# Moving tile 0's prompt attention one step earlier against the decode attention in the merged schedule of all engines

A Trainium2 kernel in raw Bass, reviewed for correctness before it was run.

## The reference

~~~python
import jax, jax.numpy as jnp
from jax import lax
import numpy as np
D_MODEL = 1024
BATCH = 1
SEQ = 2048
DEPTH = 1
DEC_BATCH = 8
DEC_SEQ = 8
PAST_LEN = 2048
PAGE_SIZE = 128
CONV_DIM = 1024
CONV_WIDTH = 3
N_HEADS = 8
N_KV_HEADS = 2
HEAD_DIM = 128
ATT_DIM = N_HEADS * HEAD_DIM
N_IDX_HEADS = 8
IDX_DIM = 64
TOPK_MAX = 256
Q_BLOCK = 128
EPS = 1e-6
NEG_INF = -1e30
kernel_name = "gated_conv_dsa_parallel_hybrid_step"
def _proj_sizes():
    return (CONV_DIM, CONV_DIM, CONV_DIM, CONV_DIM,
            ATT_DIM, N_KV_HEADS * HEAD_DIM, N_KV_HEADS * HEAD_DIM,
            N_IDX_HEADS * IDX_DIM, IDX_DIM, N_IDX_HEADS, ATT_DIM,
            D_MODEL, D_MODEL)
def _split_proj(p):
    offs = np.cumsum(np.array(_proj_sizes()))[:-1].tolist()
    return jnp.split(p, offs, axis=-1)
def _rms(x, g):
    xf = x.astype(jnp.float32)
    xf = xf * lax.rsqrt(jnp.mean(xf * xf, axis=-1, keepdims=True) + EPS)
    return xf.astype(x.dtype) * g
def _adaln(x, c, norm_g, w_mod, b_mod):
    mod = jax.nn.silu(c) @ w_mod + b_mod
    shift, scale, gate = jnp.split(mod, 3, axis=-1)
    h = _rms(x, norm_g) * (1 + scale[:, None, :]) + shift[:, None, :]
    return h, gate[:, None, :]
def _short_conv(prev, u, conv_w):
    t = u.shape[1]
    buf = jnp.concatenate([prev.astype(u.dtype), u], axis=1)
    y = conv_w[0] * buf[:, 0:t]
    for j in range(1, CONV_WIDTH):
        y = y + conv_w[j] * buf[:, j:j + t]
    return y, buf[:, -(CONV_WIDTH - 1):]
def _index_scores(qi, wi, kidx):
    s = jnp.einsum('btid,bsd->btis', qi.astype(jnp.float32), kidx.astype(jnp.float32)) * (IDX_DIM ** -0.5)
    w = wi.astype(jnp.float32) * (N_IDX_HEADS ** -0.5)
    return jnp.einsum('btis,bti->bts', jax.nn.relu(s), w)
def _sparse_attend(q, k_sel, v_sel, valid):
    b, t = q.shape[:2]
    qg = q.reshape(b, t, N_KV_HEADS, N_HEADS // N_KV_HEADS, HEAD_DIM).astype(jnp.float32)
    logits = jnp.einsum('btkgd,btnkd->btkgn', qg, k_sel.astype(jnp.float32)) * (HEAD_DIM ** -0.5)
    logits = jnp.where(valid[:, :, None, None, :], logits, NEG_INF)
    p = jax.nn.softmax(logits, axis=-1)
    o = jnp.einsum('btkgn,btnkd->btkgd', p, v_sel.astype(jnp.float32))
    return o.reshape(b, t, ATT_DIM).astype(q.dtype)
def _gather_rows(a, idx):
    return jax.vmap(lambda ab, ib: ab[ib])(a, idx)
def _prompt_attention(q, qi, wi, k, v, kidx):
    b, s = q.shape[:2]
    topk = min(TOPK_MAX, s // 4)
    nb = s // Q_BLOCK
    key_pos = jnp.arange(s)
    def blk(args):
        qb, qib, wib, pos = args
        sc = _index_scores(qib, wib, kidx)
        sc = jnp.where(key_pos[None, None, :] <= pos[None, :, None], sc, NEG_INF)
        _, idx = lax.top_k(sc, topk)
        valid = idx <= pos[None, :, None]
        return _sparse_attend(qb, _gather_rows(k, idx), _gather_rows(v, idx), valid)
    def to_blocks(a):
        return jnp.moveaxis(a.reshape((b, nb, Q_BLOCK) + a.shape[2:]), 1, 0)
    out = lax.map(blk, (to_blocks(q), to_blocks(qi), to_blocks(wi),
                        jnp.arange(s).reshape(nb, Q_BLOCK)))
    return jnp.moveaxis(out, 0, 1).reshape(b, s, ATT_DIM)
def _sample_attention(q, qi, wi, k_new, v_new, kidx_new, pool_k, pool_v, pool_kidx, page_table):
    db, t = q.shape[:2]
    n_pages = page_table.shape[1]
    page = pool_k.shape[1]
    past = n_pages * page
    total = past + t
    topk = min(TOPK_MAX, total // 4)
    kidx_past = pool_kidx[page_table].reshape(db, past, IDX_DIM)
    kidx_all = jnp.concatenate([kidx_past.astype(kidx_new.dtype), kidx_new], axis=1)
    qpos = past + jnp.arange(t)
    sc = _index_scores(qi, wi, kidx_all)
    sc = jnp.where(jnp.arange(total)[None, None, :] <= qpos[None, :, None], sc, NEG_INF)
    _, idx = lax.top_k(sc, topk)
    valid = idx <= qpos[None, :, None]
    in_past = idx < past
    pidx = jnp.minimum(idx, past - 1)
    phys = jax.vmap(lambda pt, i: pt[i])(page_table, pidx // page)
    off = pidx % page
    nidx = jnp.clip(idx - past, 0, t - 1)
    def pick(pool, new):
        old = pool[phys, off]
        cur = _gather_rows(new, nidx)
        return jnp.where(in_past[..., None, None], old.astype(new.dtype), cur)
    return _sparse_attend(q, pick(pool_k, k_new), pick(pool_v, v_new), valid)
def _layer(x, c, conv_prev, attend, norm_g, w_mod, b_mod, w_in, conv_w, q_norm, k_norm, w_pa, w_pb, w_out):
    b, t, _ = x.shape
    h, gate = _adaln(x, c, norm_g, w_mod, b_mod)
    (u_h, u_b, u_c, z_a, q, k, v, qi, ki, wi, z_b, g_a, g_b) = _split_proj(h @ w_in)
    q = _rms(q.reshape(b, t, N_HEADS, HEAD_DIM), q_norm)
    k = _rms(k.reshape(b, t, N_KV_HEADS, HEAD_DIM), k_norm)
    v = v.reshape(b, t, N_KV_HEADS, HEAD_DIM)
    qi = qi.reshape(b, t, N_IDX_HEADS, IDX_DIM)
    conv_out, conv_state = _short_conv(conv_prev, u_c * u_h, conv_w)
    branch_a = (u_b * conv_out) * jax.nn.silu(z_a)
    branch_b = attend(q, qi, wi, k, v, ki) * jax.nn.silu(z_b)
    merged = jax.nn.sigmoid(g_a) * (branch_a @ w_pa) + jax.nn.sigmoid(g_b) * (branch_b @ w_pb)
    y = x + gate * (merged @ w_out)
    return y, k, v, ki, conv_state
def setup_inputs(seed: int = 0) -> dict:
    key = jax.random.key(seed)
    ks = jax.random.split(key, 24)
    f32 = jnp.float32
    n_pages = PAST_LEN // PAGE_SIZE
    n_used = DEC_BATCH * n_pages
    n_phys = n_used + max(1, n_used // 4)
    p_cols = int(sum(_proj_sizes()))
    page_table = jax.random.permutation(ks[0], n_phys)[:n_used].reshape(DEC_BATCH, n_pages).astype(jnp.int32)
    nrm = lambda k, shape, s: jax.random.normal(k, shape, f32) * s
    return {
        "x_prompt": nrm(ks[1], (BATCH, SEQ, D_MODEL), 1.0),
        "x_sample": nrm(ks[2], (DEC_BATCH, DEC_SEQ, D_MODEL), 1.0),
        "c_prompt": nrm(ks[3], (BATCH, D_MODEL), 1.0),
        "c_sample": nrm(ks[4], (DEC_BATCH, D_MODEL), 1.0),
        "cache_k": nrm(ks[5], (DEPTH, n_phys, PAGE_SIZE, N_KV_HEADS, HEAD_DIM), 1.0),
        "cache_v": nrm(ks[6], (DEPTH, n_phys, PAGE_SIZE, N_KV_HEADS, HEAD_DIM), 1.0),
        "cache_kidx": nrm(ks[7], (DEPTH, n_phys, PAGE_SIZE, IDX_DIM), 1.0),
        "state_conv": nrm(ks[8], (DEPTH, DEC_BATCH, CONV_WIDTH - 1, CONV_DIM), 1.0),
        "page_table": page_table,
        "norm_g": 1.0 + nrm(ks[9], (DEPTH, D_MODEL), 0.05),
        "w_mod": nrm(ks[10], (DEPTH, D_MODEL, 3 * D_MODEL), 0.5 * D_MODEL ** -0.5),
        "b_mod": nrm(ks[11], (DEPTH, 3 * D_MODEL), 0.02),
        "w_in": nrm(ks[12], (DEPTH, D_MODEL, p_cols), D_MODEL ** -0.5),
        "conv_w": nrm(ks[13], (DEPTH, CONV_WIDTH, CONV_DIM), CONV_WIDTH ** -0.5),
        "q_norm": 1.0 + nrm(ks[14], (DEPTH, HEAD_DIM), 0.05),
        "k_norm": 1.0 + nrm(ks[15], (DEPTH, HEAD_DIM), 0.05),
        "w_proj_a": nrm(ks[16], (DEPTH, CONV_DIM, D_MODEL), CONV_DIM ** -0.5),
        "w_proj_b": nrm(ks[17], (DEPTH, ATT_DIM, D_MODEL), ATT_DIM ** -0.5),
        "w_out": nrm(ks[18], (DEPTH, D_MODEL, D_MODEL), D_MODEL ** -0.5),
    }
def reference(x_prompt, x_sample, c_prompt, c_sample, cache_k, cache_v, cache_kidx, state_conv, page_table,
              norm_g, w_mod, b_mod, w_in, conv_w, q_norm, k_norm, w_proj_a, w_proj_b, w_out):
    yp, ys = x_prompt, x_sample
    kp, vp, kip, cp = [], [], [], []
    kss, vss, kis, css = [], [], [], []
    for l in range(DEPTH):
        wl = (norm_g[l], w_mod[l], b_mod[l], w_in[l], conv_w[l], q_norm[l], k_norm[l],
              w_proj_a[l], w_proj_b[l], w_out[l])
        prev0 = jnp.zeros((yp.shape[0], CONV_WIDTH - 1, CONV_DIM), yp.dtype)
        yp, k1, v1, ki1, c1 = _layer(yp, c_prompt, prev0, _prompt_attention, *wl)
        kp.append(k1); vp.append(v1); kip.append(ki1); cp.append(c1)
        pk, pv, pki = cache_k[l], cache_v[l], cache_kidx[l]
        def attend_s(q, qi, wi, k, v, ki, pk=pk, pv=pv, pki=pki):
            return _sample_attention(q, qi, wi, k, v, ki, pk, pv, pki, page_table)
        ys, k2, v2, ki2, c2 = _layer(ys, c_sample, state_conv[l], attend_s, *wl)
        kss.append(k2); vss.append(v2); kis.append(ki2); css.append(c2)
    return (yp, ys, jnp.stack(kp), jnp.stack(vp), jnp.stack(kip), jnp.stack(cp),
            jnp.stack(kss), jnp.stack(vss), jnp.stack(kis), jnp.stack(css))
_drawn_inputs = setup_inputs
def setup_inputs(seed=0):
    import zlib
    import numpy as np
    out = dict(_drawn_inputs(seed))
    spreads = {}
    factors = {'cache_k': 6.474, 'cache_v': 5.188, 'cache_kidx': 5.534, 'q_norm': 8.0}
    for name, (base, spread) in spreads.items():
        noise = np.random.default_rng([zlib.crc32(name.encode()), seed]).standard_normal(out[name].shape)
        drawn = base * np.exp(spread * noise) if base else spread * noise
        out[name] = __import__('jax').numpy.asarray(drawn.astype(out[name].dtype))
    for name, factor in factors.items():
        out[name] = (out[name] * factor).astype(out[name].dtype)
    return out
~~~

## The kernel before

This version passed the check below.

Parts that the change does not touch are left out, as marked.

~~~python
from contextlib import ExitStack
import numpy as np
import concourse.bass as bass
from concourse import mybir
F32, F32R = mybir.dt.float32, mybir.dt.float32r
BF16, F16 = mybir.dt.bfloat16, mybir.dt.float16
U32, I32 = mybir.dt.uint32, mybir.dt.int32
ALU = mybir.AluOpType
ACT = mybir.ActivationFunctionType
AX_X = mybir.AxisListType.X
P = 128
D = 1024
SEQ = 2048
NSEQ, NNEW = 8, 8
PAGE = 128
NPAGES = 16
PAST = NPAGES * PAGE
RUN = PAST // P
PER_PAGE = PAGE // RUN
HEADS, KV, HD = 8, 2, 128
IH, ID = 8, 64
TOPK = 256
EPS = 1e-6
NEG = -1e30
TILE = 512
TILES = SEQ // TILE
BLOCKS = TILE // P
KC = D // P
NS = NSEQ * NNEW
STEPS = 28
ACT_COPIES = 3
LATE_COPIES = SEQ // (2 * P)
SIZES = [("uh", 1024), ("ub", 1024), ("uc", 1024), ("za", 1024), ("q", 1024), ("k", 256), ("v", 256),
         ("qi", 512), ("ki", 64), ("wi", 8), ("zb", 1024), ("ga", 1024), ("gb", 1024)]
OFFSET = {}
# ... lines 36 to 39 left out
PROJ_A = [("ki", 0)] + [("qi", i) for i in range(IH // 2)] + [("q", h) for h in range(HEADS)] \
    + [("k", h) for h in range(KV)] + [("v", h) for h in range(KV)]
PROJ_B = [(n, f) for f in range(KC) for n in ("uh", "uc", "ub", "za")] \
    + [(n, f) for f in range(KC) for n in ("ga", "pa")] \
    + [("gb", f) for f in range(KC)] + [("zb", f) for f in range(KC)]
OUT_B = [("pb", f) for f in range(KC)]
OUT_Y = [("wo", f) for f in range(KC)]
GEMMS = [(t, n, f) for t in range(TILES) for n, f in PROJ_A + PROJ_B + OUT_B + OUT_Y]
WEIGHTS = len(GEMMS) // TILES
def parts(t):
    return ("P", "S") if t == 0 else ("P",)
PRODUCTS = [(j, p) for j, (t, n, f) in enumerate(GEMMS) for p in parts(t)]
PBANK = {jp: i % 4 for i, jp in enumerate(PRODUCTS)}
# ... lines 53 to 63 left out
def program(nc, ins, outs, plan):
    known = bool(plan)
    ctx = ExitStack()
    def signal(name, by=1):
        return Signal(ctx.enter_context(nc.semaphore(name)), plan.setdefault(name, {}), known, by)
# ... lines 69 to 85 left out
    KT = at("KT", [P, KV, SEQ], F32, rKT)
    V = at("V", [P, SEQ // P, KV * HD], F32, rV)
    KIH = at("KIH", [P, SEQ], F32R, rKH)
    KIL = at("KIL", [P, SEQ], F32R, rKL)
    HTH = at("HTH", [P, KC, TILE], F32R, rH)
    HTL = at("HTL", [P, KC, TILE], F32R, rH + 16384)
    LP = [at("LP0", [P, 2, 2, TILE], F32, rM)] + [at("LP", [P, 2, 2, SEQ], F32, rH)] * (TILES - 1)
    BBH = at("BBH", [P, KC, TILE], F32R, rH)
    BBL = at("BBL", [P, KC, TILE], F32R, rH + 16384)
    WR = [at(f"WR{i}", [P, KC, P], F32, rW + 8192 * i) for i in range(3)]
    WLH = [at(f"WLH{i}", [P, 2, KC, P], F32R, rW + 8192 * i) for i in range(3)]
    WL, WH = ([a[:, part] for a in WLH] for part in range(2))
    XN = at("XN", [P, BLOCKS, D], F32, rB)
    SQ = [at(f"SQ{i}", [P, TILE], F32, rB + 2048 * i) for i in range(2)]
    RS = [at(f"RS{i}", [P, TILE], F32, rB + 2048 * (2 + i)) for i in range(2)]
    QO = [at(f"QO{i}", [P, TILE], F32, rB + 2048 * (4 + i)) for i in range(2)]
    KO = [at(f"KO{i}", [P, BLOCKS, P], F32, a) for i, a in enumerate((rB + 2048 * 6, rB + 24576))]
    KIO = at("KIO", [P, BLOCKS, ID], F32, rB + 2048 * 7)
    AS = at("AS", [P, 4, TILE], F32, rB + 16384)
    QSQ = [at(f"QSQ{i}", [P, TILE], F32, rB + 24576 + 2048 * i) for i in range(4)]
    BAH = at("BAH", [P, KC, TILE], F32R, rB)
    BAL = at("BAL", [P, KC, TILE], F32R, rB + 16384)
    SZB = at("SZB", [P, KC, TILE], F32, rB)
    GB = at("GB", [P, KC, TILE], F32, rB + 16384)
    KLOW = at("KLOW", [P, KV, SEQ], F32R, rKT)
    KHIGH = at("KHIGH", [P, KV, SEQ], F32R, rB + 16384)
    XR = [at(f"XR{i}", [P, BLOCKS, P], F32, rB + 16384 + 2048 * i) for i in range(2)]
    YO = [at(f"YO{i}", [P, BLOCKS, P], F32, rB + 20480 + 2048 * i) for i in range(2)]
    QI = at("QI", [P, IH, TILE], F32R, rM)
    BB = at("BB", [P, HEADS, TILE], F32, rM)
    SC = at("SC", [P, BLOCKS, SEQ], F32, rS)
    MGH = at("MGH", [P, KC, TILE], F32R, rS)
    MGL = at("MGL", [P, KC, TILE], F32R, rS + 16384)
    MW = [at(f"MW{i}", [P, KC, TILE], F32, a) for i, a in enumerate((rS, rS + 16384, rB + 16384, rKT))]
    MCHUNKS = 3 * D // TILE
    MORDER = [0, 2, 1, 3, 4, 5]
    mod_place = lambda q: MORDER.index(q)
    U = own("U", [P, TILE + 2])
    rT = region(5 * 2048)
    T = [at(f"T{i}", [P, TILE], F32, rT + 2048 * i) for i in range(5)]
    QU = [at(f"QU{i}", [P, 2, P], F32, rT + 3 * 2048 + 2048 * i) for i in range(2)]
    QLOW = [at(f"QLOW{i}", [P, 2, P], F32R, rT + 3 * 2048 + 2048 * i) for i in range(2)]
    QHIGH = [at(f"QHIGH{i}", [P, 2, P], F32R, rT + 3 * 2048 + 1024 + 2048 * i) for i in range(2)]
    rJ = region(4224)
    JUNK = at("JUNK", [P, PAST + NS], BF16, rJ)
    RB = [at(f"RB{i}", [P, 256], F32, rJ + 1024 * i) for i in range(2)]
    OB = [at(f"OB{i}", [P, 256], F32, rJ + 2048 + 1024 * i) for i in range(2)]
    rGT = region(2 * TILE)
    GT = at("GT", [P, TILE], F16, rGT)
    BD = own("BD", [P, TILE], F16)
    ident = own("ident", [P, P])
    ones = own("ones", [P, P])
    COL = own("COL", [P, 58])
    MOD = own("MOD", [P, 24, 9])
    AM = own("AM", [P, KC, 9])
    WI = own("WI", [P, BLOCKS, IH])
    RQ = own("RQ", [P, BLOCKS, HEADS])
    HALO = own("HALO", [P, KC, 2])
    SMALL = own("SMALL", [P, 96])
    PFX = own("PFX", [P, TILE])
    MROW = [PFX, T[1]]
    HIN = [[T[3][:, :], T[4][:, :], T[2][:, :], U[:, 0:TILE]]] + [[T[3][:, :], T[4][:, :]]] * (TILES - 1)
# ... lines 148 to 151 left out
    EPSC = small(20, 1)
    LO, HI, MID, CNT, NEED, ABS = (small(24 + 6 * i, 5) for i in range(6))
    PM = small(60, 16).rearrange("p (u h c) -> p u h c", u=2, h=2)
    NM = small(76, 4).rearrange("p (u h) -> p u h", u=2)
    SUM = small(80, 4).rearrange("p (u h) -> p u h", u=2)
    RIN = small(84, 4).rearrange("p (u h) -> p u h", u=2)
    TAKEN = own("TAKEN", [P, 5])
# ... lines 159 to 161 left out
    WIDE = (TILE + NS) // 2
    FIRST = {what: [at(f"{what}0{x}", [P, KC, 2, WIDE], F32R, a + 2 * KC * WIDE * 4 * x) for x in range(2)]
             for what, a in (("H", rH - 4096), ("BA", rB), ("BB", rH - 4096), ("MG", rS - 4096))}
    LATER = {"H": (HTH, HTL), "BA": (BAH, BAL), "BB": (BBH, BBL), "MG": (MGH, MGL)}
# ... lines 166 to 192 left out
    CO = at("CO", [2, D], F32, rM + 12288)
# ... lines 194 to 216 left out
    PT = [[at(f"PT{i}", [P, TILE], F32, rM + 8192 + 2048 * i) for i in range(3)]] + [T[0:3]] * (TILES - 1)
    BBT = [SZB] + [BB] * (TILES - 1)
    ROWS = at("ROWS", [58, P], F32, rT)
    C9 = at("C9", [9, D], F32, rM + 4096)
    ST16 = at("ST16", [2 * NSEQ, D], F32, rM + 8192)
    SCT = at("SCT", [P, KC, 32], F32, rM + 12288)
    TABLE = own("TABLE", [P, NSEQ], I32)
    PIECE = own("PIECE", [P, 1], I32)
    TABLEF = own("TABLEF", [P, NSEQ])
    PIECEF = own("PIECEF", [P, 1])
    ROW = own("ROW", [P, NSEQ], U32)
    QROW = own("QROW", [P, 4, NSEQ], U32)
    QROWF = at("QROWF", [P, 4, NSEQ], F32, rGT)
    PS = ctx.enter_context(nc.psum_tensor("ps", [P, 8, TILE], F32))
    ps = [PS[:, i, :] for i in range(8)]
    def product_of(j, p):
        b = PBANK[j, "P"]
        if GEMMS[j][0]:
            return ps[b][:, :]
        return PS[:, b:b + 2, 0:TILE // 2] if p == "P" else PS[:, b:b + 2, TILE // 2:WIDE]
    RANGE, LOW = ps[7][:, 256:261], ps[7][:, 264:269]
    rows_in = signal("rows_in", 16)
    mw_in = [signal(f"mw_in{i}", 16) for i in range(4)]
    x_in, xs_in = signal("x_in", 16), signal("xs_in", 16)
    biased, conv_t, conv_store, constants_v, xs_mod = (
        signal(n) for n in ("biased", "conv_t", "conv_store", "constants_v", "xs_mod"))
    abs_values = plan.setdefault("abs_values", {})
    PAIRS = range(NSEQ // 2)
    GROUPS = [(e, kv) for e in range(2) for kv in range(KV)]
    PAGE_USES = [("k", 0, 0, 0), ("k", 0, 0, 1)]
    for u in range(NSEQ // 2 + 1):
        for c in range(4):
            after = (u, c + 1) if c < 3 else (u + 1, 0)
            late = (u - 1, c - 1) if c else (u - 2, 3)
            PAGE_USES += [("k", *after, e) for e in range(2) if after[0] in PAIRS]
            PAGE_USES += [("v", *late, e) for e in range(2) if late[0] in PAIRS]
    PAGE_USES += [("v", NSEQ // 2 - 1, 3, e) for e in range(2)]
    LEAD = 5
    use_step = lambda what, u, c, e: 4 * u + c - 1 if what == "k" else 4 * u + c + 5
    PAGE_SLOT, PAGE_AHEAD, PAGE_STEP = [0, 1, 2, 3, 16, 17, 18], [None] * 7, [None] * 7
    turns_end = {x: (-1, None) for x in (*range(6, 12), *range(12, 16))}
    turns_end[0], turns_end[16] = (use_step(*PAGE_USES[0]), 0), (use_step(*PAGE_USES[4]), 4)
    for n in range(7, len(PAGE_USES)):
        step = use_step(*PAGE_USES[n])
        x = min((x for x in turns_end if step < 16 or x not in range(12, 16)), key=lambda x: turns_end[x][0])
        PAGE_SLOT.append(x)
        PAGE_STEP.append(max(turns_end[x][0], PAGE_STEP[-1] or -1))
        PAGE_AHEAD.append(turns_end[x][1])
        turns_end[x] = (step, n)
    page_slot = lambda *use: PAGE_SLOT[PAGE_USES.index(use)]
    def page_free(engine, n):
        what, u, c, e = PAGE_USES[n]
        engine.wait_ge(*(s_kt.at(u, c, 2 * e + 1) if what == "k" else s_pv.at(u, c)))
    key_slot = lambda c, g: 4 * (c % 2) + g
    first_row = lambda e, kv: 64 * e + 32 * kv
    by_slot = lambda row: row.rearrange("t (q i) -> t i q", i=RUN)
    SAMPLE_ITEMS = NSEQ * 4 // 2
    sample_groups = lambda i: [divmod(n, 4) for n in (2 * i, 2 * i + 1)] if 0 <= i < SAMPLE_ITEMS else []
    AFTER_PAGES = range(len(PROJ_A) + len(PROJ_B), len(PROJ_A) + len(PROJ_B) + 3)
    w_in_ = [signal(f"w_in{i}", 16) for i in range(3)]
    w_out = [signal(f"w_out{i}", 16) for i in range(3)]
    q_in = [signal(f"q_in{i}", 16) for i in range(2)]
    ma_in = [signal(f"ma_in{i}", 16) for i in range(2)]
    xr_in = [signal(f"xr_in{i}", 16) for i in range(2)]
    table_in, table_row, piece, kx_dup = signal("table_in", 16), signal("table_row"), signal("piece"), signal("kx_dup")
    kx_in = [signal(f"kx_in{i}", 16) for i in range(2)]
    pg_in = [signal(f"pg_in{i}", 16) for i in range(19)]
    q_out = [signal(f"q_out{i}", 16) for i in range(2)]
    ma_out = [signal(f"ma_out{i}", 16) for i in range(2)]
    y_out = [signal(f"y_out{i}", 16) for i in range(2)]
    k_out, ki_out, v_out, s_out = (signal(n, 16) for n in ("k_out", "ki_out", "v_out", "s_out"))
    constants = signal("constants")
    dve_step, pool_step, act_step = signal("dve_step"), signal("pool_step"), signal("act_step")
    silu_c, prep_t, prep_c = signal("silu_c"), signal("prep_t"), signal("prep_c")
    mod_mm, mod_row, mod_t, mod_ready = signal("mod_mm"), signal("mod_row"), signal("mod_t"), signal("mod_ready")
# ... lines 292 to 319 left out
    q_scratch = nc.dram_tensor("q_scratch", [TILES, P, HEADS, TILE], F32).ap()
    gb_scratch = nc.dram_tensor("gb_scratch", [TILES, KC, P, TILE], F32).ap()
    ma_scratch = nc.dram_tensor("ma_scratch", [TILES, KC, P, TILE], F32).ap()
    w_scratch = nc.dram_tensor("w_scratch", [WEIGHTS, P, 2 * KC * P], F32).ap()
# ... lines 324 to 335 left out
    UNITS = [(b, pr) for b in range(BLOCKS) for pr in range(HEADS // 2)]
    PT_USES = [(t, u, c) for t in range(TILES) for u, (b, pr) in enumerate(UNITS) for c in range((BLOCKS * t + b + 2) // 2)]
    PT_NUMBER = {use: n for n, use in enumerate(PT_USES)}
# ... lines 339 to 342 left out
    acc_bank = lambda t, u: 6 + u % 2 if t else 4
    in_units = lambda k: 0 <= k < len(UNITS)
    p_copied = lambda t, u, c: (p_copy_a if on_act(t, u, c) else p_copy).at(t, u, c)
    def p_free(engine, t, u, c):
# ... lines 347 to 353 left out
    NORMED = {"P": [i for i, (n, f) in enumerate(PROJ_A) if n == "k"],
              "S": [i for i, (n, f) in enumerate(PROJ_A) if n in ("k", "q")]}
    STAGED = {"P": [i for i, (n, f) in enumerate(PROJ_A) if n != "q"], "S": list(range(len(PROJ_A)))}
    STAGES = {"P": 4, "S": 8}
    stage = lambda i, p: (AS if p == "P" else sAS)[:, STAGED[p].index(i) % STAGES[p], :]
    quads = lambda i: [PROJ_A[i][1] // 4] if PROJ_A[i][0] == "q" and PROJ_A[i][1] % 4 == 3 else []
    SHARES = [{"q": 10, "k": 5, "v": 9}.get(n, 0) for n, f in PROJ_A]
# ... lines 361 to 549 left out
    def _(act):
# ... lines 551 to 743 left out
            for b in index_blocks(t):
                if b not in late_blocks(t):
                    block_mask(t, b)
            if t == 0:
                act.wait_ge(*mask.at(t, "S"))
                act.activation(sBIAS[:, :], sSC[:, :], ACT.Copy, scale=-NEG).then_inc(*biased.mark(t, "S"))
        def sample_keys_copy(u, c, g):
            act.wait_ge(*s_kt.at(u, c, g))
            if c >= 2:
                act.wait_ge(*s_qk.at(u, c - 2))
            elif u:
                act.wait_ge(*s_qk.at(u - 1, c + 2))
            elif c == 0:
                for j in range(AFTER_PAGES[0] - 3, AFTER_PAGES[0]):
                    act.wait_ge(*w_out[j % 3].at(j))
                act.wait_ge(*gb_out.at(0, KC - 1))
            act.activation(sKPT[key_slot(c, g)][:, :], ps[bank("s_kt", u, c, g)][:, :], ACT.Copy
                           ).then_inc(*s_kt_act.mark(u, c, g))
        def sample_probabilities(u, c):
            act.wait_ge(*s_row_max.at(u))
            row = sL[(u + 1) % 2][:, c * TILE:(c + 1) * TILE] if c < 4 else sLN[u % 2][:, :]
            act.activation(row, row, ACT.Exp, bias=sNM[:, u % 2:u % 2 + 1],
                           accum_out=sPARTS[u % 2][:, c:c + 1]).then_inc(*s_exp.mark(u, c))
        def sample_turned(u, c):
            act.wait_ge(*s_pt.at(u, c))
            src = ps[bank("s_pt", u, c)]
            if c < 4:
                ins_ = act.activation(sPT[c][:, :, :], src[:, :].rearrange("p (a b) -> p a b", a=4), ACT.Copy)
            else:
                if u == 0:
                    act.wait_ge(*ma_out[0].at(0, KC - 2))
                    act.wait_ge(*ma_out[1].at(0, KC - 1))
                ins_ = act.activation(sPTN[:, :], src[0:NS, 0:P], ACT.Copy)
            ins_.then_inc(*s_pt_copy.mark(u, c))
        def both_attentions():
            sample_keys_copy(0, 0, 0)
            sample_keys_copy(0, 0, 2)
            for s in range(len(UNITS) + LEAD + 2):
                (u, c), after, k = divmod(s, 4), divmod(s + 1, 4), s - LEAD
                if c == 0 and u - 1 in PAIRS:
                    sample_turned(u - 1, 4)
                if in_units(k - 1):
                    copy_p(0, k - 1, 0)
                if u - 1 in PAIRS:
                    sample_turned(u - 1, c)
                if after[0] in PAIRS:
                    sample_keys_copy(*after, 0)
                if in_units(k):
                    exponentials(0, k)
                if s == len(UNITS) + LEAD:
                    act.wait_ge(*s_attn.at(PAIRS[-1]))
                    act.activation(sample_part("BB", 0), sBB[:, :, :].rearrange("p k (e x) -> p k e x", e=2), ACT.Copy
                                   ).then_inc(*bb_high.mark(0, 0, "S"))
                    attn_high(0, [4])
                if in_units(k - 1) and unit_groups(0, k - 1) > 1:
                    copy_p(0, k - 1, 1)
                if s == len(UNITS) + LEAD:
                    attn_high(0, [5])
                if after[0] in PAIRS:
                    sample_keys_copy(*after, 2)
                if k >= 0 and in_units(k + 2):
                    query_high(0, k + 2)
                if c == 3 and u in PAIRS:
                    sample_probabilities(u, 4)
                    sample_probabilities(u, 0)
                elif c < 3 and u - 1 in PAIRS:
                    sample_probabilities(u - 1, c + 1)
                if s == len(UNITS) + LEAD - 2:
                    split_high(AFTER_PAGES[0])
                if s == len(UNITS) + LEAD - 1:
                    attn_high(0, range(4))
                if s == len(UNITS) + LEAD:
                    split_high(AFTER_PAGES[1])
        def key_high(t, f):
            kv, cols = key_quarter(t, f)
            if f == 0:
                act.wait_ge(*gb_out.at(t, KC - 1))
            act.activation(KHIGH[:, kv, cols], KT[:, kv, cols], ACT.Copy).then_inc(*k_high.mark(t, f))
        def query_high(t, u):
            act.wait_ge(*q_in[u % 2].at(t, u))
            act.activation(QHIGH[u % 2][:, :, :], QU[u % 2][:, :, :], ACT.Copy).then_inc(*q_high.mark(t, u))
        def exponentials(t, u):
            w = width(BLOCKS * t + UNITS[u][0])
            for hh in range(2):
                act.wait_ge(*row_max.at(t, u, hh))
                row = LP[t][:, u % 2, hh, 0:w]
                act.activation(row, row, ACT.Exp, bias=NM[:, u % 2, hh:hh + 1],
                               accum_out=SUM[:, u % 2, hh:hh + 1]).then_inc(*expd.mark(t, u, hh))
        def copy_p(t, u, c):
            n = BLOCKS * t + UNITS[u][0] + 1
            act.wait_ge(*p_t.at(t, u, c))
            if u == 0 and c == 0:
                act.wait_ge(*ma_out[0].at(t, KC - 2))
                act.wait_ge(*ma_out[1].at(t, KC - 1))
            p_free(act, t, u, c)
            m = 256 * min(2, n - 2 * c)
            act.activation(PT[t][p_slot(t, u, c)][:, 0:m], ps[bank("tr", t, u, c)][:, 0:m], ACT.Copy
                           ).then_inc(*p_copy_a.mark(t, u, c))
        def attend(t):
            for u in range(len(UNITS) + 1):
                if u < len(UNITS):
                    exponentials(t, u)
                if u + 2 < len(UNITS):
                    query_high(t, u + 2)
                if u < len(UNITS):
                    for c in range(unit_groups(t, u)):
                        if on_act(t, u, c):
                            copy_p(t, u, c)
                if u == len(UNITS) - 1:
# ... lines 853 to 944 left out
    def _(pe):
# ... lines 946 to 1146 left out
        def both_attentions():
# ... lines 1148 to 1176 left out
                    ins_ = mm(ps[0][r:r + 32, 0:n], query(u, e, kv), sKPT[key_slot(c, g)][:, :] if c < 4 else sKT[:, kv, :],
                              False, True, skip_group_check=True)
                ins_.then_inc(*s_qk.mark(u, c))
                freed[0] = s_logits.at(u, c)
            def turn_probabilities(u, c):
                pe.wait_ge(*s_exp.at(u, c))
                b = turn_bank("s_pt", u, c)
                if c < 4:
                    for i in range(4):
                        ins_ = turn(ps[b][:, i * P:(i + 1) * P], sL[(u + 1) % 2][:, (4 * c + i) * P:(4 * c + i + 1) * P])
                else:
                    ins_ = turn(ps[b][0:NS, 0:P], sLN[u % 2][:, :])
                ins_.then_inc(*s_pt.mark(u, c))
                freed[b] = s_pt_copy.at(u, c)
            def values(u, c, i):
                if i == 0:
                    pe.wait_ge(*s_pt_copy.at(u, c))
                    for e in range(2):
                        pe.wait_ge(*pg_in[page_slot("v", u, c, e)].at("v", u, c, e))
                    if c == 0:
                        claim(7)
                        for e, kv in GROUPS:
                            r = first_row(e, kv)
                            mm(ps[7][r:r + 32, 0:HD], sPTN[:, r:r + 32], sV[:, kv * HD:(kv + 1) * HD], True, True,
                               skip_group_check=True)
                for e, kv in GROUPS:
                    r = first_row(e, kv)
                    ins_ = mm(ps[7][r:r + 32, 0:HD], sPT[c][:, i, r:r + 32],
                              sPG[page_slot("v", u, c, e)][:, i, kv * HD:(kv + 1) * HD], False, True, skip_group_check=True)
                if i == 3:
                    ins_.then_inc(*s_pv.mark(u, c))
            def turn_back(u):
                pe.wait_ge(*s_scaled.at(u))
                turn(ps[7][:, P:2 * P], RB[0][:, 0:P]).then_inc(*s_turned.mark(u))
                freed[7] = s_attn.at(u)
            for g in range(4):
                keys(0, 0, g)
            for s in range(len(UNITS) + LEAD + 1):
                (u, c), after, k = divmod(s, 4), divmod(s + 1, 4), s - LEAD
                late = (u - 1, c - 1) if c else (u - 2, 3)
                if in_units(k):
                    unit_logits(0, k)
                if in_units(k - 2):
                    turn_out(0, k - 2)
                if u in PAIRS:
                    logits(u, c)
                if in_units(k - 1):
                    for hh in range(2):
                        pe.wait_ge(*expd.at(0, k - 1, hh))
                    turn_p(0, k - 1, 0, 3)
                if c == 1 and u - 2 in PAIRS:
                    turn_back(u - 2)
                if u - 1 in PAIRS:
                    if c == 0:
                        turn_probabilities(u - 1, 4)
                    turn_probabilities(u - 1, c)
                for x in range(4):
                    if x == 2 and in_units(k - 1) and unit_groups(0, k - 1) > 1:
                        turn_p(0, k - 1, 1, 3)
                    if after[0] in PAIRS:
                        keys(*after, x)
                    if late[0] in PAIRS:
                        values(*late, x)
                    if x in (0, 3) and in_units(k - 1) and x // 3 < unit_groups(0, k - 1):
                        group_values(0, k - 1, x // 3)
                if c == 1 and u in PAIRS:
                    logits(u, 4)
        ring = {"qk": 0, "tr": 0}
        def turn_p(t, u, c, b=None):
            n = BLOCKS * t + UNITS[u][0] + 1
            if b is None:
                b = 3 + ring["tr"] % 3
                ring["tr"] += 1
            banks["tr", t, u, c] = b
            claim(b)
            for kk in range(min(2, n - 2 * c)):
                for hh in range(2):
                    k = 2 * c + kk
                    ins_ = turn(ps[b][:, (2 * kk + hh) * P:(2 * kk + hh + 1) * P], LP[t][:, u % 2, hh, k * P:(k + 1) * P])
            ins_.then_inc(*p_t.mark(t, u, c))
# ... lines 1257 to 1340 left out
        FIRST_HALF, SECOND_HALF = range(KC // 2), range(KC // 2, KC)
# ... lines 1342 to 1432 left out
    def _(dve):
# ... lines 1434 to 1711 left out
                dve.wait_ge(*s_qk.at(u, c - 2))
            elif u:
                dve.wait_ge(*s_qk.at(u - 1, c + 2))
            elif c == 0:
                for j in range(AFTER_PAGES[0] - 3, AFTER_PAGES[0]):
                    dve.wait_ge(*w_out[j % 3].at(j))
                dve.wait_ge(*gb_out.at(0, KC - 1))
            dve.tensor_copy(sKPT[key_slot(c, g)][:, :], ps[bank("s_kt", u, c, g)][:, :]).then_inc(*s_kt_dve.mark(u, c, g))
        def sample_logits(u, c):
            row = sL[(u + 1) % 2][:, c * TILE:(c + 1) * TILE] if c < 4 else sLN[u % 2][:, :]
            dve.wait_ge(*s_qk.at(u, c))
            dve.tensor_scalar(row, ps[0][:, 0:TILE if c < 4 else NS], 1.0, -3e38, ALU.mult, ALU.max,
                              accum_out=sMAX[u % 2][:, c:c + 1]).then_inc(*s_logits.mark(u, c))
            if c == 3:
                dve.wait_ge(*s_logits.at(u, c))
                dve.tensor_reduce(sNM[:, u % 2:u % 2 + 1], sMAX[u % 2][:, 0:5], AX_X, ALU.max, negate=True).then_inc(*s_row_max.mark(u))
        def sample_scale(u):
            dve.wait_ge(*s_pv.at(u, 3))
            dve.tensor_scalar(RB[0][:, 0:P], ps[7][:, 0:P], sRIN[:, u % 2:u % 2 + 1], None, ALU.mult).then_inc(*s_scaled.mark(u))
        def sample_put(u):
            dve.wait_ge(*s_turned.at(u))
            for kv in range(KV):
                tokens = slice(2 * u * NNEW, 2 * (u + 1) * NNEW)
                ins_ = dve.tensor_tensor(
                    sBB[:, 4 * kv:4 * kv + 4, tokens].rearrange("p g (s t) -> p s g t", s=2),
                    ps[7][:, P:2 * P].rearrange("p (s k g t) -> p s k g t", s=2, k=KV, g=4)[:, :, kv],
                    sSZB[:, 4 * kv:4 * kv + 4, tokens].rearrange("p g (s t) -> p s g t", s=2), ALU.mult)
            ins_.then_inc(*s_attn.mark(u))
        def sample_sum(u):
            dve.wait_ge(*s_exp.at(u, 3))
            link(dve.tensor_reduce(sSUM[:, u % 2:u % 2 + 1], sPARTS[u % 2][:, 0:5], AX_X, ALU.add))
            link(dve.reciprocal(sRIN[:, u % 2:u % 2 + 1], sSUM[:, u % 2:u % 2 + 1]))
        def both_attentions():
            dve.wait_ge(*gate_mul.at(0, KC - 1, "P"))
            dve.wait_ge(*evac.at(len(PROJ_A) + len(PROJ_B) - 1, "S"))
            sample_keys_copy(0, 0, 1)
            sample_keys_copy(0, 0, 3)
            for s in range(len(UNITS) + LEAD + 2):
                (u, c), after, k = divmod(s, 4), divmod(s + 1, 4), s - LEAD
                if c == 2 and u in PAIRS:
                    sample_logits(u, 4)
                if in_units(k):
                    mask_logits(0, k)
                if in_units(k - 2):
                    finish(0, k - 2)
                if u in PAIRS:
                    sample_logits(u, c)
                if c == 1 and u - 2 in PAIRS:
                    sample_put(u - 2)
                if s == len(UNITS) + LEAD:
                    attn_low(0, 1)
                    attn_low(0, 3)
                if in_units(k - 1):
                    unit_sum(0, k - 1)
                if after[0] in PAIRS:
                    sample_keys_copy(*after, 1)
                    sample_keys_copy(*after, 3)
                if in_units(k - 1):
                    scale(0, k - 1)
                if c == 0 and u - 2 in PAIRS:
                    sample_scale(u - 2)
                if c == 3 and u - 1 in PAIRS:
                    sample_sum(u - 1)
            attn_low(0, 5)
            attn_low(0, 7)
        def mask_logits(t, u):
            blk, pr = UNITS[u]
            runs = pieces(width(BLOCKS * t + blk))
            if u >= 2:
                dve.wait_ge(*pv.at(t, u - 2))
            if pr == 0:
                dve.wait_ge(*(biased if blk in index_blocks(t) else causal).at(t, blk))
            for hh in range(2):
                for x, (c, n) in enumerate(runs):
                    dve.wait_ge(*qk.at(t, u, hh, c))
                    ins_ = dve.tensor_tensor_reduce(LP[t][:, u % 2, hh, c:c + n], ps[bank("qk", t, u, hh, c)][:, 0:n],
                                                    scores(t)[:, blk, c:c + n], RQ[:, blk, 2 * pr + hh:2 * pr + hh + 1],
                                                    -3e38, ALU.add, ALU.max, PM[:, u % 2, hh, x:x + 1])
                    ins_.then_inc(*logits.mark(t, u, hh, c))
                dve.wait_ge(*logits.at(t, u, hh, runs[-1][0]))
                dve.tensor_reduce(NM[:, u % 2, hh:hh + 1], PM[:, u % 2, hh, 0:len(runs)], AX_X, ALU.max, negate=True
                                  ).then_inc(*row_max.mark(t, u, hh))
        def scale(t, u):
            dve.wait_ge(*pv.at(t, u))
            for hh in range(2):
                ins_ = dve.tensor_scalar(OB[u % 2][:, hh * HD:(hh + 1) * HD], ps[acc_bank(t, u)][:, hh * HD:(hh + 1) * HD],
                                         RIN[:, u % 2, hh:hh + 1], None, ALU.mult)
# ... lines 1799 to 1929 left out
    def _(pool):
# ... lines 1931 to 1938 left out
        pool.memset(ones[:, :], 1.0).then_inc(*constants.mark("all"))
        def split_low(j):
            if j < WEIGHTS:
                pool.wait_ge(*w_high.at(j))
                pool.tensor_tensor(WL[j % 3][:, :, :], WR[j % 3][:, :, :], WH[j % 3][:, :, :].bitcast(F32), ALU.subtract
                                   ).then_inc(*w_split.mark(j))
        def gather(out, cache, s, sig):
            rows = cache.rearrange("n (c r) d -> (n c) (r d)", c=PER_PAGE)
            pool.indirect_dma_start(out, None, rows, bass.IndirectOffsetOnAxis(ap=ROW[:, s:s + 1], axis=0)).then_inc(*sig)
        def gather_index_keys(s):
            if s == 0:
                pool.wait_ge(*table_row.at())
                pool.wait_ge(*mod_mm.at(MCHUNKS - 1))
            if s >= 2:
                pool.wait_ge(*kx_dup.at(s - 2))
            gather(sKR[s % 2][:, :, :].rearrange("p i d -> p (i d)"), ins["cache_kidx"][0], s, kx_in[s % 2].mark(s))
        def gather_pages(n):
            what, u, c, e = PAGE_USES[n]
            slot = PAGE_SLOT[n]
            if n < 4:
                pool.wait_ge(*kx_t.at(NSEQ - 1, 3))
            elif n == 4:
                pool.wait_ge(*s_score_t.at(4))
            elif n < 7:
                pool.wait_ge(*kx_dup.at(NSEQ - 1))
            elif PAGE_AHEAD[n] is None:
                pool.wait_ge(*product.at(AFTER_PAGES[0] - 1, "S"))
                if slot in range(12, 16):
                    for j in range(AFTER_PAGES[0] - 3, AFTER_PAGES[0]):
                        pool.wait_ge(*w_out[j % 3].at(j))
            else:
                page_free(pool, PAGE_AHEAD[n])
            rows = ins["cache_" + what][0].rearrange("n (c r) h d -> (n c) (r h d)", c=4 * PER_PAGE)
            s = 2 * u + e
            pool.indirect_dma_start(sPG[slot][:, :, :].rearrange("p i d -> p (i d)"), None, rows,
                                    bass.IndirectOffsetOnAxis(ap=QROW[:, c, s:s + 1], axis=0)).then_inc(*pg_in[slot].mark(*PAGE_USES[n]))
        def both_attentions():
            for s in range(-1, len(UNITS) + LEAD + 2):
                for n in range(7, len(PAGE_USES)):
                    if PAGE_STEP[n] == s:
                        gather_pages(n)
                k = s - LEAD
                if k >= 0 and in_units(k + 2):
                    query_low(0, k + 2)
                if s == len(UNITS) + LEAD - 2:
                    split_low(AFTER_PAGES[0])
                if s == len(UNITS) + LEAD - 1:
                    whole_keys(0)
            attn_low(0, 0)
            attn_low(0, 2)
            sample_low(0)
            attn_low(0, 4)
            split_low(AFTER_PAGES[1])
            attn_low(0, 6)
        def h_low(t, k):
            pool.wait_ge(*h_high.at(t, k, "P"))
            pool.tensor_tensor(part(t, "H", 1, k, "P"), paired(t, h_in(t, k)), part(t, "H", 0, k, "P").bitcast(F32), ALU.subtract
                               ).then_inc(*h_ready.mark(t, k, "P"))
        def sample_h_low(h):
            ks = slice(4 * h, 4 * h + 4)
            pool.wait_ge(*h_high.at(0, "S", h))
            pool.tensor_tensor(sample_part("H", 1, ks), T[0][:, 4 * h * NS:4 * (h + 1) * NS].rearrange("p (k e x) -> p k e x", k=4, e=2),
                               sample_part("H", 0, ks).bitcast(F32), ALU.subtract).then_inc(*h_ready.mark(0, "S", h))
        def fill_future(t):
            for b in range(BLOCKS):
                i = BLOCKS * t + b
                row = scores(t)[:, b, 0:width(i)]
                if b in index_blocks(t):
                    pool.wait_ge(dve_step.sem, abs_values[t, b] if known else 1)
                else:
                    link(pool.memset(row, 0.0))
                pool.affine_select(out=row[:, i * P:], in_=row[:, i * P:], compare_op=ALU.is_ge, fill=NEG, base=0,
                                   pattern=[[-1, P]], channel_multiplier=1).then_inc(*causal.mark(t, b))
            if t == 0:
                pool.wait_ge(dve_step.sem, abs_values[t, "S"] if known else 1)
                new = sSC[:, PAST:PAST + NS]
                v = new.rearrange("p (s t) -> p s t", s=NSEQ)
                link(pool.affine_select(out=new, in_=new, compare_op=ALU.is_ge, fill=NEG, base=0, pattern=[[-1, NS]],
                                        channel_multiplier=1))
                pool.affine_select(out=v, in_=v, compare_op=ALU.is_ge, fill=NEG, base=NNEW - 1, pattern=[[NNEW, NSEQ], [0, NNEW]],
                                   channel_multiplier=-1).then_inc(*causal.mark(t, "S"))
            causal.values[t,] = causal.n
        def conv_input(f, j):
            for p in parts(t):
# ... lines 2023 to 2148 left out
_INS = ["x_prompt", "x_sample", "c_prompt", "c_sample", "cache_k", "cache_v", "cache_kidx", "state_conv", "page_table",
        "norm_g", "w_mod", "b_mod", "w_in", "conv_w", "q_norm", "k_norm", "w_proj_a", "w_proj_b", "w_out"]
_OUTS = [("y_prompt", (1, SEQ, D)), ("y_sample", (NSEQ, NNEW, D)), ("k_prompt", (1, 1, SEQ, KV, HD)),
# ... lines 2152 to 2154 left out
def declare(nc, arrays):
    ins = {n: nc.dram_tensor("in_" + n, a.shape, mybir.dt.from_np(a.dtype), kind="ExternalInput").ap() for n, a in arrays.items()}
    outs = {n: nc.dram_tensor("out_" + n, shape, F32, kind="ExternalOutput").ap() for n, shape in _OUTS}
# ... lines 2158 to 2170 left out
~~~

## The change

For tile 0, `both_attentions` interleaves the 16 prompt attention units with the decode-sequence attention, one step at a time on every engine. The change starts the prompt units one step sooner by lowering `LEAD` from 5 to 4. The work tied to the end of the decode attention (last `sample_put`, splitting of the attention output, first output-projection weights, `whole_keys`) stays at its old step through a new constant `LAST_PUT`. The tensor engine's loop leaves the last unit's `turn_out` outside, as before.

~~~diff
--- before.py
+++ after.py
@@ -250,9 +250,10 @@
             late = (u - 1, c - 1) if c else (u - 2, 3)
             PAGE_USES += [("k", *after, e) for e in range(2) if after[0] in PAIRS]
             PAGE_USES += [("v", *late, e) for e in range(2) if late[0] in PAIRS]
     PAGE_USES += [("v", NSEQ // 2 - 1, 3, e) for e in range(2)]
-    LEAD = 5
+    LEAD = 4
+    LAST_PUT = 4 * (NSEQ // 2 + 1) + 1
     use_step = lambda what, u, c, e: 4 * u + c - 1 if what == "k" else 4 * u + c + 5
     PAGE_SLOT, PAGE_AHEAD, PAGE_STEP = [0, 1, 2, 3, 16, 17, 18], [None] * 7, [None] * 7
     turns_end = {x: (-1, None) for x in (*range(6, 12), *range(12, 16))}
     turns_end[0], turns_end[16] = (use_step(*PAGE_USES[0]), 0), (use_step(*PAGE_USES[4]), 4)
@@ -777,9 +778,9 @@
             ins_.then_inc(*s_pt_copy.mark(u, c))
         def both_attentions():
             sample_keys_copy(0, 0, 0)
             sample_keys_copy(0, 0, 2)
-            for s in range(len(UNITS) + LEAD + 2):
+            for s in range(LAST_PUT + 2):
                 (u, c), after, k = divmod(s, 4), divmod(s + 1, 4), s - LEAD
                 if c == 0 and u - 1 in PAIRS:
                     sample_turned(u - 1, 4)
                 if in_units(k - 1):
@@ -789,16 +790,16 @@
                 if after[0] in PAIRS:
                     sample_keys_copy(*after, 0)
                 if in_units(k):
                     exponentials(0, k)
-                if s == len(UNITS) + LEAD:
+                if s == LAST_PUT:
                     act.wait_ge(*s_attn.at(PAIRS[-1]))
                     act.activation(sample_part("BB", 0), sBB[:, :, :].rearrange("p k (e x) -> p k e x", e=2), ACT.Copy
                                    ).then_inc(*bb_high.mark(0, 0, "S"))
                     attn_high(0, [4])
                 if in_units(k - 1) and unit_groups(0, k - 1) > 1:
                     copy_p(0, k - 1, 1)
-                if s == len(UNITS) + LEAD:
+                if s == LAST_PUT:
                     attn_high(0, [5])
                 if after[0] in PAIRS:
                     sample_keys_copy(*after, 2)
                 if k >= 0 and in_units(k + 2):
@@ -807,13 +808,13 @@
                     sample_probabilities(u, 4)
                     sample_probabilities(u, 0)
                 elif c < 3 and u - 1 in PAIRS:
                     sample_probabilities(u - 1, c + 1)
-                if s == len(UNITS) + LEAD - 2:
+                if s == LAST_PUT - 2:
                     split_high(AFTER_PAGES[0])
-                if s == len(UNITS) + LEAD - 1:
+                if s == LAST_PUT - 1:
                     attn_high(0, range(4))
-                if s == len(UNITS) + LEAD:
+                if s == LAST_PUT:
                     split_high(AFTER_PAGES[1])
         def key_high(t, f):
             kv, cols = key_quarter(t, f)
             if f == 0:
@@ -1210,14 +1211,14 @@
                 turn(ps[7][:, P:2 * P], RB[0][:, 0:P]).then_inc(*s_turned.mark(u))
                 freed[7] = s_attn.at(u)
             for g in range(4):
                 keys(0, 0, g)
-            for s in range(len(UNITS) + LEAD + 1):
+            for s in range(LAST_PUT + 1):
                 (u, c), after, k = divmod(s, 4), divmod(s + 1, 4), s - LEAD
                 late = (u - 1, c - 1) if c else (u - 2, 3)
                 if in_units(k):
                     unit_logits(0, k)
-                if in_units(k - 2):
+                if in_units(k - 2) and k - 2 < len(UNITS) - 1:
                     turn_out(0, k - 2)
                 if u in PAIRS:
                     logits(u, c)
                 if in_units(k - 1):
@@ -1745,9 +1746,9 @@
             dve.wait_ge(*gate_mul.at(0, KC - 1, "P"))
             dve.wait_ge(*evac.at(len(PROJ_A) + len(PROJ_B) - 1, "S"))
             sample_keys_copy(0, 0, 1)
             sample_keys_copy(0, 0, 3)
-            for s in range(len(UNITS) + LEAD + 2):
+            for s in range(LAST_PUT + 2):
                 (u, c), after, k = divmod(s, 4), divmod(s + 1, 4), s - LEAD
                 if c == 2 and u in PAIRS:
                     sample_logits(u, 4)
                 if in_units(k):
@@ -1757,9 +1758,9 @@
                 if u in PAIRS:
                     sample_logits(u, c)
                 if c == 1 and u - 2 in PAIRS:
                     sample_put(u - 2)
-                if s == len(UNITS) + LEAD:
+                if s == LAST_PUT:
                     attn_low(0, 1)
                     attn_low(0, 3)
                 if in_units(k - 1):
                     unit_sum(0, k - 1)
@@ -1972,18 +1973,18 @@
             s = 2 * u + e
             pool.indirect_dma_start(sPG[slot][:, :, :].rearrange("p i d -> p (i d)"), None, rows,
                                     bass.IndirectOffsetOnAxis(ap=QROW[:, c, s:s + 1], axis=0)).then_inc(*pg_in[slot].mark(*PAGE_USES[n]))
         def both_attentions():
-            for s in range(-1, len(UNITS) + LEAD + 2):
+            for s in range(-1, LAST_PUT + 2):
                 for n in range(7, len(PAGE_USES)):
                     if PAGE_STEP[n] == s:
                         gather_pages(n)
                 k = s - LEAD
                 if k >= 0 and in_units(k + 2):
                     query_low(0, k + 2)
-                if s == len(UNITS) + LEAD - 2:
+                if s == LAST_PUT - 2:
                     split_low(AFTER_PAGES[0])
-                if s == len(UNITS) + LEAD - 1:
+                if s == LAST_PUT - 1:
                     whole_keys(0)
             attn_low(0, 0)
             attn_low(0, 2)
             sample_low(0)
~~~

## The check

The check is the build for the chip, then a run in the instruction-level simulator with its race detector on. The run must end, and the outputs must be finite and agree with the reference within bounds. The ways it can end:

A. it passes
B. a data race: two accesses to the same memory (SBUF, PSUM or DRAM) that nothing orders, a PSUM bank conflict among them
C. a semaphore race: a wait that different increments can meet, or an increment or clear that is not ordered with a wait and can change what the wait sees
D. deadlock or hang: instructions wait on each other for ever, whether the build finds the cycle, the simulator stops, or the run times out
E. NaN or inf turns up in an output or on the way
F. wrong values: finite, but they differ from the reference by more than the check allows
G. a read of memory that was never written or still holds another tile's data, or an access out of bounds
H. the build refuses the kernel: no space, an operand or instruction that the hardware rules do not allow, or a check of the builder such as low-precision accumulation
I. the chip stops the program with an error

## The review, before the run

**Numbers.** `len(UNITS)` is 4 × 4 = 16. `LAST_PUT = 4 * (NSEQ // 2 + 1) + 1` is 21, the old `len(UNITS) + LEAD`. All loop lengths are unchanged: ACT and DVE run s = 0..22, PE 0..21, Pool -1..22. Decode work stays at its step; only `k = s - LEAD` moves.

**Counts.** Unit logits run at s = 4..19 and `group_values` at 5..20. `scale(0, 15)` moves from DVE step 21 to 20. PE's `k - 2` would now reach 15, and the new guard stops at 14. One `turn_out(0, 15)` therefore still lies after the loop, as in the old version. No signal gains or loses a mark.

**Pages.** `use_step`, `PAGE_SLOT` and `PAGE_STEP` do not use `LEAD`. Working the allocator through puts the last value pages (3,3) in slots 0 and 16, and (3,2) in slots 11 and 6. ACT's `attn_high(0, range(4))` at step 20 may write over dead pages. It follows `copy_p(0, 15, ...)`, whose `p_t` comes from PE step 20, so it is ordered after `values(3, 2, ...)`. Pool's `attn_low` should inherit that order from ACT's high part.

**Queries and keys.** Pool and ACT still prepare unit k + 2 two steps ahead of PE. `whole_keys(0)` stays at step 20, while the last unit logits move to 19. Safe.

**Start.** LP0 is first written at step 4. PE's logits come after the index products that read QI. PT keeps its `ma_out` wait at `u == 0 and c == 0`. A hidden overlap with LP0 is a small risk.

**PSUM.** Bank reuse goes through `claim`/`freed`. Inside a step, the order of PE and DVE does not depend on k mod 4: `unit_logits`, `turn_out`, `logits`, `turn_back` against `mask_logits`, `finish`, `sample_logits`, `sample_put`. It holds as long as both engines do the same items in the same step.

**Least trusted place: DVE step 21.** That pairing breaks here.
- `if in_units(k - 2): finish(0, k - 2)` has no matching guard. Before, k - 2 = 15 came at step 22, after step 21's `sample_put(3)`, `attn_low(0, 1)` and `attn_low(0, 3)`.
- Now k - 2 = 21 - 4 - 2 = 15, so `finish(0, 15)` stands before all three.
- `finish(0, 15)` must wait for `turn_out(0, 15)`, which PE issues only after its loop.

Whether this closes a cycle depends on where PE's hidden tail has that `turn_out`.
- If it comes directly after `both_attentions`, it needs only `scale(0, 15)` from DVE step 20, and the change works.
- If it comes after the `FIRST_HALF` of the first `pb` product, that half needs heads 0..3 in both parts, including DVE's `attn_low(0, 1)` and `attn_low(0, 3)`.
- In tile 0 prompt and decode columns share the matmul layout (`WIDE` = 288 = 256 + 32). The half therefore also needs the decode `bb_high`, which ACT writes after `act.wait_ge(*s_attn.at(PAIRS[-1]))`.
- `s_attn(3)` comes from `sample_put(3)`, now behind `finish(0, 15)`. PE would wait for DVE and ACT, ACT for DVE, and DVE for PE.

Visible signs favour the second layout. `FIRST_HALF`/`SECOND_HALF` exist. The last `turn_out` is kept out of the loop. The old DVE step ran `attn_low` 1 and 3 before `scale(0, 15)`, which makes sense if PE starts the first half before turning unit 15. ACT also prepares heads 0..3 and two weights ahead.

**Numerics, shapes, reads.** No arithmetic, shape or access pattern changes. Every buffer still has its writer first.

Chances: A 29%, B 5%, C 2%, D 60%, E 0.5%, F 1.5%, G 1%, H 0.5%, I 0.5%.

Forecast: D

## The result

The version deadlocked.

~~~text
DeadlockException: Deadlock detected!
simulate(): machine quiescent with 48 timeline(s) still parked — deadlock:
  core 0 I-13043: parked on DeviceAcquire { device: Engine { engine: PE, component: WAIT_STAGE }, role: OTHER, parts: DeviceParts { mask: 65535, mode: 0 } }
  core 0 I-13043: parked on SemWait { wait: SyncWait { sync_type: semaphore, id: 232, ant_name: Some("bb_low_pool"), wait_mode: sem_ge_imm, wait_value: Some(3), wait_reg: None }, receive_overhead_ns: 29 }
  core 0 I-13044: parked on DeviceAcquire { device: Engine { engine: PE, component: WAIT_STAGE }, role: OTHER, parts: DeviceParts { mask: 65535, mode: 0 } }
  core 0 I-13045: parked on DeviceAcquire { device: Engine { engine: PE, component: WAIT_STAGE }, role: OTHER, parts: DeviceParts { mask: 65535, mode: 0 } }
  core 0 I-13046: parked on DeviceAcquire { device: Engine { engine: PE, component: WAIT_STAGE }, role: OTHER, parts: DeviceParts { mask: 65535, mode: 0 } }
  core 0 I-13047: parked on DeviceAcquire { device: Engine { engine: PE, component: WAIT_STAGE }, role: OTHER, parts: DeviceParts { mask: 65535, mode: 0 } }
  core 0 I-13048: parked on DeviceAcquire { device: Engine { engine: PE, component: WAIT_STAGE }, role: OTHER, parts: DeviceParts { mask: 65535, mode: 0 } }
  core 0 I-13050: parked on DeviceAcquire { device: Engine { engine: PE, component: WAIT_STAGE }, role: OTHER, parts: DeviceParts { mask: 65535, mode: 0 } }
  core 0 I-28599: parked on SemWait { wait: SyncWait { sync_type: semaphore, id: 221, ant_name: Some("turned"), wait_mode: sem_ge_imm, wait_value: Some(16), wait_reg: None }, receive_overhead_ns: 7 }
  core 0 I-28601: parked on DeviceAcquire { device: Engine { engine: DVE, component: WAIT_STAGE }, role: OTHER, parts: DeviceParts { mask: 65535, mode: 0 } }
  core 0 I-28602: parked on DeviceAcquire { device: Engine { engine: DVE, component: WAIT_STAGE }, role: OTHER, parts: DeviceParts { mask: 65535, mode: 0 } }
  core 0 I-28604: parked on DeviceAcquire { device: Engine { engine: DVE, component: WAIT_STAGE }, role: OTHER, parts: DeviceParts { mask: 65535, mode: 0 } }
  core 0 I-28606: parked on DeviceAcquire { device: Engine { engine: DVE, component: WAIT_STAGE }, role: OTHER, parts: DeviceParts { mask: 65535, mode: 0 } }
  core 0 I-28608: parked on DeviceAcquire { device: Engine { engine: DVE, component: WAIT_STAGE }, role: OTHER, parts: DeviceParts { mask: 65535, mode: 0 } }
  core 0 I-28610: parked on DeviceAcquire { device: Engine { engine: DVE, component: WAIT_STAGE }, role: OTHER, parts: DeviceParts { mask: 65535, mode: 0 } }
[cut]
~~~

## Why

**The lines.** PE was given a new guard and DVE was not.
- PE: `if in_units(k - 2) and k - 2 < len(UNITS) - 1:` before `turn_out(0, k - 2)`.
- DVE: `if in_units(k - 2):` before `finish(0, k - 2)`, unchanged.

**The arithmetic.** There are 16 units and `LAST_PUT` is 4 × 5 + 1 = 21. With `LEAD = 5`, DVE reached `finish(0, 15)` at s = 22, because 22 - 5 - 2 = 15. With `LEAD = 4` it reaches it at s = 21, because 21 - 4 - 2 = 15. On PE the guard stops the loop's turns at unit 14, so `turn_out(0, 15)` lies after the loop, in lines left out.

**Code order at s = 21.**
- DVE: `finish(0, 15)`, then `sample_put(3)` (u = 5, so u - 2 = 3), then `attn_low(0, 1)` and `attn_low(0, 3)`.
- ACT: `act.wait_ge(*s_attn.at(PAIRS[-1]))`, then the decode part of `BB`, then `attn_high(0, [4])`.
- Pool, after its loop: `attn_low(0, 0)`, `attn_low(0, 2)`, `sample_low(0)`, `attn_low(0, 4)`.
- PE, after its loop: the instruction that waits for `bb_low_pool`, and somewhere behind it `turn_out(0, 15)`.

**The message.** I-28599 is parked on `turned` with `wait_value: Some(16)`; its line names no engine, but the parked DVE instructions follow it in number and `finish` is DVE's. Tile 0 has 16 units, so with one mark per unit this is unit 15's turn. PE is parked on `bb_low_pool` with `wait_value: Some(3)`. PE runs its stream in order and the 16th `turned` mark has not come, so the last turn must stand behind that wait. This places the hidden call.

The third mark of `bb_low_pool` fits Pool's third tail call, `sample_low(0)`. If that call marks another signal, the third would be `attn_low(0, 4)`. Both depend on ACT work that stands behind the `s_attn` wait, assuming `sample_low` waits for the decode high part. The cycle is:
1. PE waits for Pool's low part.
2. Pool waits for ACT's high part.
3. ACT waits for `s_attn` of pair 3, marked by `sample_put(3)`.
4. DVE has `sample_put(3)` behind `finish(0, 15)`, which waits for PE's last turn.

`sample_put(3)` would not have been held by its own input. PE's `turn_back(3)` is inside the loop at s = 21, and its `s_scaled` comes from DVE's step 20.

**Why it passed before.** `finish(0, 15)` stood one step after `sample_put(3)` and the two `attn_low` calls. PE could then get its low parts and reach the turn.

**Smallest repair, not run.** No repair is shown. Put the same bound on DVE, `if in_units(k - 2) and k - 2 < len(UNITS) - 1:`, and call `finish(0, len(UNITS) - 1)` after the loop, before `attn_low(0, 5)`. That restores the old order around `sample_put(3)` and takes the wait for PE's last turn out of its way, which breaks this cycle; whether the version then passes is not shown. Another way, also not run, is to turn unit 15 inside PE's loop and take out the hidden later call. It depends on lines not printed.

**Nothing to do with it.** The `LAST_PUT` replacements keep the value 21. The page schedule does not use `LEAD`.

**Not settled.** The tool's list is cut, so no ACT or Pool wait is printed. The bodies of `sample_low`, `attn_low` and `finish` and PE's tail are left out.

## On a chip

It would hang on a chip too: the waits form a cycle, and the TensorEngine page of the Trainium skill says matmuls stay in program order, with only weight loads pulled ahead. The skill's page on debugging hangs names unsatisfiable semaphore waits as a cause of kernel hangs, which end in an execution timeout. No chip run is shown.

## The review in hindsight

The forecast was right, and the deciding step was to compare the two engines' bounds for the same unit: "`if in_units(k - 2): finish(0, k - 2)` has no matching guard." The review then counted s = 21 and saw that `finish(0, 15)` had moved in front of `sample_put(3)`. It stated what the outcome hung on, the place of the hidden last `turn_out`, and argued from visible signs that this turn stands behind work that needs the split parts. The run bears that out; that it stands after a `FIRST_HALF` is not shown.

One link is incomplete. It wrote "PE would wait for DVE and ACT, ACT for DVE, and DVE for PE." The run has PE parked on `bb_low_pool`, so Pool is a member of the cycle. Pool's tail was printed: `sample_low(0)` is its third call, before `attn_low(0, 4)`. Counting those calls would have suggested that Pool also stands behind ACT's `s_attn` wait. The engine at the root, DVE, and the line there were named correctly.

## What to carry to other kernels

When a software-pipelined schedule is shifted, recount for every engine at which step the last item falls, and compare the guards pairwise. When the producer's loop gets a bound, check where the consumer's wait for that item now falls. Then look at what stands behind that wait in the consumer's own order: work there that the producer needs before it issues that item closes a cycle, although no mark is lost and all counts agree.
